# A change to a kernel

A Trainium2 kernel in raw Bass. Each change is traced through the code before it is run; then its result is given, and at the end why.

## The inputs

From the reference program:

~~~python
D_MODEL = 1024
BATCH = 1
SEQ = 512
DEPTH = 2
N_MIXERS = 2
N_A = (DEPTH + 1) // 2
N_B = DEPTH // 2
HG_EXPAND = 128
HG_HEADS = D_MODEL // 128
HG_FDIM = HG_HEADS * HG_EXPAND
HG_VDIM = D_MODEL // HG_HEADS
HG_CHUNK = 64
FOX_HEAD_DIM = 64
FOX_HEADS = D_MODEL // FOX_HEAD_DIM
FOX_BLOCK = 128
D_FF = 4 * D_MODEL
N_MOD = 6
EPS = 1e-6
kernel_name = "hybrid_hgrn2_fox_adaln_block"
_drawn_inputs = setup_inputs
def setup_inputs(seed: int = 0) -> dict:
    key = jax.random.key(seed)
    ks = jax.random.split(key, 20)
    D, F = D_MODEL, HG_FDIM
    nrm = jax.random.normal
    return {
        "x": nrm(ks[0], (BATCH, SEQ, D), jnp.float32),
        "c": nrm(ks[1], (BATCH, D), jnp.float32),
        "w_mod": nrm(ks[2], (DEPTH, D, N_MOD * D), jnp.float32) * (0.5 * D ** -0.5),
        "b_mod": nrm(ks[3], (DEPTH, N_MOD * D), jnp.float32) * 0.02,
        "norm1_w": 1.0 + 0.05 * nrm(ks[4], (DEPTH, D), jnp.float32),
        "norm2_w": 1.0 + 0.05 * nrm(ks[5], (DEPTH, D), jnp.float32),
        "hg_w_in": nrm(ks[6], (N_A, D, 2 * F + 2 * D), jnp.float32) * D ** -0.5,
        "hg_w_out": nrm(ks[7], (N_A, D, D), jnp.float32) * D ** -0.5,
        "hg_lb": 0.5 * nrm(ks[8], (DEPTH + 1, F), jnp.float32),
        "hg_gn_w": 1.0 + 0.05 * nrm(ks[9], (N_A, HG_VDIM), jnp.float32),
        "fox_w_in": nrm(ks[10], (N_B, D, 4 * D + FOX_HEADS), jnp.float32) * D ** -0.5,
        "fox_b_f": jax.random.uniform(ks[11], (N_B, FOX_HEADS), jnp.float32, 1.0, 4.0),
        "fox_qn_w": 1.0 + 0.05 * nrm(ks[12], (N_B, FOX_HEAD_DIM), jnp.float32),
        "fox_kn_w": 1.0 + 0.05 * nrm(ks[13], (N_B, FOX_HEAD_DIM), jnp.float32),
        "fox_w_out": nrm(ks[14], (N_B, D, D), jnp.float32) * D ** -0.5,
        "mlp_w1": nrm(ks[15], (DEPTH, D, D_FF), jnp.float32) * D ** -0.5,
        "mlp_w2": nrm(ks[16], (DEPTH, D_FF, D), jnp.float32) * D_FF ** -0.5,
        "final_w": 1.0 + 0.05 * nrm(ks[17], (D,), jnp.float32),
    }
def setup_inputs(seed=0):
    import zlib
    import numpy as np
    out = dict(_drawn_inputs(seed))
    spreads = {}
    factors = {'norm1_w': 3.949,
     'hg_lb': 8.0,
     'hg_gn_w': 4.854,
     'fox_qn_w': 21.494,
     'fox_kn_w': 8.0,
     'norm2_w': 4.5}
    for name, (base, spread) in spreads.items():
        noise = np.random.default_rng([zlib.crc32(name.encode()), seed]).standard_normal(out[name].shape)
        drawn = base * np.exp(spread * noise) if base else spread * noise
        out[name] = __import__('jax').numpy.asarray(drawn.astype(out[name].dtype))
    for name, factor in factors.items():
        out[name] = (out[name] * factor).astype(out[name].dtype)
    return out
~~~

## The kernel

This version passes the check below. Parts that the changes do not touch are left out, as marked.

~~~python
import numpy as np
import concourse.bass as bass
import concourse.mybir as mybir
from concourse.alu_op_type import AluOpType as ALU
from contextlib import ExitStack
F32 = mybir.dt.float32
F32R = mybir.dt.float32r
BF16 = mybir.dt.bfloat16
U8 = mybir.dt.uint8
ACT = mybir.ActivationFunctionType
AX = mybir.AxisListType
P = 128
T = 512
TT = T // P
D = 1024
KT = D // P
EPS = 1e-6
HEADS = 16
DH = 64
GROUPS = 4
GH = 2
FH = 4
GW = D // GROUPS
FF = 4 * D
HALF = FF // 2 // P
Q_IN, Q_OUT, Q_MLP = 0, 8, 10
LAYER_QUADS = 26
# ... lines 28 to 33 left out
def build(nc, x_t, c_row, stream, mod_rows, w_forget, params, out_t):
    keep = ExitStack()
    with keep:
        def sem(name):
            return keep.enter_context(nc.semaphore(name))
        def sb(name, shape, dt, ctx=keep):
# ... lines 40 to 47 left out
        small = sb("small", [P, 64], F32)
        dots = sb("dots", [P, 4], F32)
        qkw = sb("qkw", [P, 1], F32)
        ident = sb("ident", [P, P], F32)
# ... lines 52 to 57 left out
        den = sb("den", [P, 64], F32)
        meand = sb("meand", [P, 2], F32)
        scr = [sb(f"scr{i}", [P, T], F32) for i in range(2)]
        sqb = sb("sqb", [P, T], F32)
        acc = sb("acc", [P, T], F32)
# ... lines 63 to 76 left out
        y0 = [sb(n, [P, KT, T], F32R, hg) for n in ("y0hi", "y0lo")]
# ... lines 78 to 82 left out
        wfs = [sb(n, [P, D], F32R, mlp0) for n in ("wfhi", "wflo")]
# ... lines 84 to 86 left out
        qkt = [sb(n, [P, TT, GW], F32, fox) for n in ("qt", "kt")]
        qkT = [sb(n, [P, 4, T], F32, fox) for n in ("qT", "kT")]
        vt = sb("vt", [P, TT, 2 * GW], F32, fox)
        gs = sb("gs", [P, 2, T], F32, fox)
        ot = sb("ot", [P, TT, GW], F32, fox)
        prob = sb("prob", [P, 2, T], F32, fox)
        pT = sb("pT", [P, 2, T], F32, fox)
        fb = sb("fb", [P, 2 * FH, T], F32, fox)
        h2 = [sb(n, [P, KT, T], F32R, fox) for n in ("h2hi", "h2lo")]
        y1 = [sb(n, [P, KT, T], F32R, fox) for n in ("y1hi", "y1lo")]
# ... lines 97 to 102 left out
        ps = [keep.enter_context(nc.psum_tensor(f"bank{i}", [P, T], F32)) for i in range(8)]
        raw_in = [sem(f"raw_in{i}") for i in range(4)]
        w_hi, w_lo = sem("w_hi"), sem("w_lo")
        pe_blk = sem("pe_blk")
# ... lines 107 to 118 left out
        x_sq, x_upd = sem("x_sq"), sem("x_upd")
        x_acc = sem("x_acc")
        n_sum, n_var, n_rst, n_dg, n_bc = (sem(n) for n in ("n_sum", "n_var", "n_rst", "n_dg", "n_bc"))
        h_t, h_hi, h_lo = (sem(n) for n in ("h_t", "h_hi", "h_lo"))
        ev_q, ev_f, ev_v, ev_g = (sem(n) for n in ("ev_q", "ev_f", "ev_v", "ev_g"))
# ... lines 124 to 128 left out
        y_t, y_hi, y_lo = (sem(n) for n in ("y_t", "y_hi", "y_lo"))
        ff_r, ff_sq, ff_hi, ff_lo = (sem(n) for n in ("ff_r", "ff_sq", "ff_hi", "ff_lo"))
        f_w, f_wl, f_pe, f_ln, f_out, f_dram = (
            sem(n) for n in ("f_w", "f_wl", "f_pe", "f_ln", "f_out", "f_dram"))
        f_bc = [sem(f"f_bc{i}") for i in range(2)]
        fx_q, fx_v, fx_g = (sem(n) for n in ("fx_q", "fx_v", "fx_g"))
        fss = sem("fss")
        f_var, f_rst, f_nrm, f_tr, f_te = (sem(n) for n in ("f_var", "f_rst", "f_nrm", "f_tr", "f_te"))
        s_pe, s_ns, s_p, s_tr, s_pt, s_pv, s_rd, s_o = (
            sem(n) for n in ("s_pe", "s_ns", "s_p", "s_tr", "s_pt", "s_pv", "s_rd", "s_o"))
        ot_tr = sem("ot_tr")
        fy_t, fy_hi, fy_lo = (sem(n) for n in ("fy_t", "fy_hi", "fy_lo"))
        out_t_ready, out_done = sem("out_t_ready"), sem("out_done")
        NORM_SQ = [1, 2, 4, 5, 7]
        UPD = [0, KT, 3 * KT, 4 * KT]
        NORM_BANKS = [ps[2:4]] + [ps[6:8]] * 4
        DG = [sqb, acc]
        UNITS = FH * TT
        full = [[i] for i in range(10)] + [[10, 11], [12, 13], [14, 15]]
        HALVES = [full] * (GROUPS - 1) + [[[0], [1], [2], [3]] + [[]] * 9]
# ... lines 149 to 155 stand in the diff
        def col(t, i):
            return t[:, bass.ds(i, 1)]
# ... lines 158 to 164 stand in the diff
            sp.dma_start(par[:, :], params).then_inc(par_in, 16)
            sp.dma_start(cb[:, :], c_row.partition_broadcast(P)).then_inc(c_in, 16)
            sp.dma_start(x[:, :, :], x_t).then_inc(x_in, 16)
            def first_rows(k):
                rows = mod_rows[0:2 * KT].rearrange("(h m) p k -> p h m k", h=2)
                sp.dma_start(modf[:, :, :].rearrange("p (h m) k -> p h m k", h=2)[:, :, k, :],
                             rows[:, :, k, :]).then_inc(modf_in[k], 16)
            def weight(quad, j):
                sp.dma_start(raw[:, j, :], stream[bass.ds(quad * 4 + j, 1)].rearrange("b p n -> (b p) n")
# ... lines 174 to 191 left out
            def both(first, end, ahead):
                with sp.Fori(first, end) as q:
# ... lines 194 to 197 left out
            def alone(first, end):
                with sp.Fori(first, end) as q:
# ... lines 200 to 213 left out
        def _(act):
            def hi_ahead(quad, j):
                act.wait_ge(pe_blk, quad * 4 + j + 1)
                act.wait_ge(raw_in[j], quad * 16 + 32)
                S.activation(whi[:, j, :], raw[:, j, :], ACT.Copy).then_inc(w_hi, 1)
            def norm(n, h, shift, first=False):
                for k in range(KT):
                    act.wait_ge(h_t, n * KT + k + 1)
                    S.activation(h[0][:, k, :], scr[k % 2][:, :], ACT.Identity,
                                 bias=mod[:, shift + k:shift + k + 1]).then_inc(h_hi, 1)
            act.wait_ge(c_in, 16)
            S.activation(cb[:, :], cb[:, :], ACT.Silu).then_inc(cact, 1)
            act.wait_ge(lb_mx, 1)
            S.activation(lbc[:, 24:48], lbc[:, 0:24], ACT.Exp).then_inc(lb_ex, 1)
            act.wait_ge(x_in, 16)
            for k in range(KT):
                if k:
                    act.wait_ge(x_acc, k)
                S.activation(sqb[:, :], x[:, k, :], ACT.Square).then_inc(x_sq, 1)
            for j in range(4):
                act.wait_ge(raw_in[j], 16)
                S.activation(whi[:, j, :], raw[:, j, :], ACT.Copy).then_inc(w_hi, 1)
            norm(0, h0, SH1)
            def hg_dense(s, b):
# ... lines 238 to 240 left out
                act.wait_ge(pe_blk, n + 1)
                if b < 2:
                    S.activation(hgate[:, j, :], ps[6 + j][:, :], ACT.Silu).then_inc(ev_g, 1)
                elif b < 4:
                    if g >= 2:
                        act.wait_ge(y_t, 2 * (g - 2) + 2)
                    S.activation(hq[:, at, :], ps[4 + j][:, :], ACT.Silu).then_inc(ev_q, 1)
                elif b < 6:
                    S.activation(hf[:, at, :], ps[6 + j][:, :], ACT.Sigmoid)
                    S.activation(hk[:, at, :], ps[6 + j][:, :], ACT.Sigmoid, scale=-1.0).then_inc(ev_f, 1)
                elif b == 7:
                    for i in range(2):
                        S.activation(hv[:, 2 * i:2 * i + 2, GW * (g % 2):GW * (g % 2) + GW],
                                     ps[4 + i][:, :].rearrange("p (t v) -> p t v", v=GW), ACT.Copy).then_inc(ev_v, 1)
                hi_ahead(n // 4, n % 4)
            def hg_core(s, slot):
                p0 = 2 * (s % 2)
                if slot == 9:
                    for j in range(GH):
                        act.wait_ge(lvl, 20 * s + 18 + 2)
                        S.activation(hf[:, p0 + j, :], ps[j][:, :], ACT.Copy)
                        S.activation(hk[:, p0 + j, 256:512], ps[2][:, 256 * j:256 * j + 256], ACT.Copy).then_inc(off, 1)
                elif slot == 10:
                    for j in range(GH):
                        act.wait_ge(o_pe, 2 * s + j + 1)
                        S.activation(hk[:, p0 + j, :], ps[3 - j][:, :], ACT.Square)
                        S.activation(hq[:, p0 + j, :], ps[3 - j][:, :], ACT.Copy).then_inc(o_ev, 1)
                elif slot == 12:
                    for j in range(GH):
                        act.wait_ge(y_t, 2 * s + j + 1)
                        S.activation(y0[0][:, 2 * s + j, :], scr[j][:, :], ACT.Copy).then_inc(y_hi, 1)
            for b in range(2, 8):
                hg_dense(-1, b)
            for s in range(GROUPS):
                for slot, ends in enumerate(ENDS[s]):
                    hg_core(s, slot)
                    for b in ends:
                        hg_dense(s, b)
            def residual(quads, q0, per, sq0, first):
                def body(q, last):
                    for j in range(4):
                        if not last:
                            hi_ahead(q0 + q, j)
                        if j % per == per - 1:
                            n = q * (4 // per) + j // per
                            act.wait_ge(x_upd, sq0 + n + 1)
                            act.wait_ge(x_acc, sq0 + n + KT)
                            S.activation(sqb[:, :], tile(x, n), ACT.Square).then_inc(x_sq, 1)
                n_loop = quads - (1 if first else 0)
                with act.Fori(0, n_loop) as q:
                    body(q, False)
                if first:
                    body(quads - 1, True)
            def mlp(layer, a, n_norm, h, sq0):
                base = layer * LAYER_QUADS + Q_MLP
                for half in range(2):
                    with act.Fori(0, 4) as q:
                        for j in range(4):
                            act.wait_ge(pe_blk, (q + base + 8 * half) * 4 + j + 1)
# ... lines 300 to 302 left out
                            S.activation(scr[j % 2][:, :], ps[j][:, :], ACT.Relu).then_inc(ff_r, 1)
                            hi_ahead(q + base + 8 * half, j)
                            act.wait_ge(ff_sq, ff_n + 1)
                            S.activation(tile(a[0], q * 4 + j), scr[j % 2][:, :], ACT.Copy).then_inc(ff_hi, 1)
                    residual(4, base + 8 * half + 4, 2, sq0 + KT * half, layer == 1 and half == 1)
            residual(2, Q_OUT, 1, 0, False)
# ... lines 309 to 311 left out
            S.activation(wfs[0][:, :], wf[:, :], ACT.Copy).then_inc(f_w, 1)
            norm(2, h2, 48 + SH1)
            act.wait_ge(f_pe, 1)
            S.activation(sqb[:, :], ps[0][:, :], ACT.Abs, bias=par[:, C_BF:C_BF + 1]).then_inc(ac, 1)
            act.wait_ge(ac, 1)
            S.activation(sqb[:, :], sqb[:, :], ACT.Exp, scale=-1.0).then_inc(ac, 1)
            act.wait_ge(ac, 2)
# ... lines 319 to 325 stand in the diff
                              fscr[FH * g:FH * g + FH, :].partition_broadcast(P)).then_inc(f_bc[g % 2], 16)
            def fox_dense(s, b):
                n = 4 * L + 6 + 8 * s + b
                g = s + 1
                act.wait_ge(pe_blk, n + 1)
                if b < 2:
                    S.activation(gs[:, b, :], ps[6 + b][:, :], ACT.Sigmoid).then_inc(fx_g, 1)
                elif b in (3, 5):
# ... lines 334 to 343 stand in the diff
                elif b == 7:
                    for i in range(2):
# ... lines 346 to 385 stand in the diff
            mlp(1, a1, 3, h3, 4 * KT)
        @block.gpsimd
        def _(pool):
            G.memset(ident[:, :], 0.0).then_inc(gp, 1)
            G.memset(mhalf[:, :], -0.5).then_inc(gp, 1)
            G.memset(ones[:, :], 1.0)
# ... lines 392 to 394 left out
            G.affine_select(out=ident[:, :], in_=ident[:, :], compare_op=ALU.not_equal, fill=1.0,
                            base=0, pattern=[[-1, P]], channel_multiplier=1).then_inc(gp, 1)
            pool.wait_ge(gp, 3)
            G.tensor_copy(identb[:, :], ident[:, :]).then_inc(gp, 1)
# ... lines 399 to 405 left out
            for lv in range(MASKED):
                pool.wait_ge(gp, n)
                if lv:
                    m = 1 << (lv - 1)
                    nb = P // (2 * m)
                    v = scr[1][:, 0:P].rearrange("p (b h m) -> p b h m", h=2, m=m)
# ... lines 412 to 420 left out
                    G.tensor_copy(masks[:, lv, :], scr[1][:, 0:P]).then_inc(gp, 1)
                    n += 4
            pool.wait_ge(gp, n)
            G.memset(scr[1][:, 0:1], 0.0).then_inc(masked, 1)
# ... lines 425 to 427 left out
            def root(ready, ready_at, n, done, at=0):
                pool.wait_ge(ready, ready_at)
                G.tensor_tensor(rst[:, at:at + n], ssq[:, at:at + n], mhalf[:, 0:n], ALU.pow).then_inc(done, 1)
            root(n_var, 1, TT, n_rst)
# ... lines 432 to 437 left out
            for s in range(GROUPS):
                p0 = 2 * (s % 2)
                for slot, ends in enumerate(ENDS[s]):
                    if 1 <= slot < SPLITS - 1:
                        m = 1 << (slot - 1)
                        shape = [P, T // (2 * m), m]
                        for j in range(GH):
                            kv = hk[:, p0 + j, :].rearrange("p (b h m) -> p b h m", h=2, m=m)
                            tv = hf[:, p0 + j, :].rearrange("p (b h m) -> p b h m", h=2, m=m)
                            pool.wait_ge(lvl, 20 * s + 2 * slot + j + 1)
# ... lines 448 to 450 left out
                            if not last:
                                pool.wait_ge(kread, 14 * s + 2 * (slot - 1) + j + 1)
                                pool.wait_ge(qup, 18 * s + 2 * slot + j + 1)
# ... lines 454 to 467 left out
            L = LAYER_QUADS
# ... lines 469 to 483 left out
        def _(pe):
            def split(quad, j):
                pe.wait_ge(w_hi, quad * 4 + j + 1)
                pe.wait_ge(w_lo, quad * 4 + j + 1)
            def product(out, w, k, hh, first, last):
                wh, wl = whi[:, w, P * k:P * k + P], wlo[:, w, P * k:P * k + P]
                PE.matmul(out, wh, hh[0], start=first, stop=False)
                PE.matmul(out, wh, hh[1], start=False, stop=False)
                return PE.matmul(out, wl, hh[0], start=False, stop=last)
            def feature_block(quad, j, bank, h, k0=0, first=True, last=True):
                split(quad, j)
                for k in range(KT):
                    mm = product(ps[bank][:, :], j, k, [h[0][:, k0 + k, :], h[1][:, k0 + k, :]],
                                 first and k == 0, last and k == KT - 1)
                mm.then_inc(pe_blk, 1)
            def norm(n):
                sums, spread = NORM_BANKS[n]
                pe.wait_ge(x_acc, KT * NORM_SQ[n])
                for t in range(TT):
                    mm = PE.matmul(sums[:, t:t + 1], cols(acc, t), meand[:, 0:1], start=True, stop=True)
                mm.then_inc(n_sum, 1)
                pe.wait_ge(n_dg, n + 1)
                for t in range(TT):
                    mm = PE.matmul(cols(spread, t), ones[:, :], cols(sqb, t), start=True, stop=True)
                mm.then_inc(n_bc, 1)
            pe.wait_ge(consts, 1)
            norm(0)
            def half_feature(n, half, bank, h):
                if half == 0:
                    split(n // 4, n % 4)
                for k in range(4 * half, 4 * half + 4):
                    mm = product(ps[bank][:, :], n % 4, k, [h[0][:, k, :], h[1][:, k, :]], k == 0, k == KT - 1)
                if half:
                    mm.then_inc(pe_blk, 1)
            def quarter_token(n, quarter, bank, h):
# ... lines 519 to 521 left out
                for k in (2 * quarter, 2 * quarter + 1):
                    w0 = slice(GW * (k % 4), GW * (k % 4) + GW)
                    for t in range(TT):
# ... lines 525 to 528 left out
                        mm = PE.matmul(o, hh, wlo[:, j, w0], start=False, stop=k == KT - 1, skip_group_check=True)
                if quarter % 2:
                    mm.then_inc(pe_blk, 1)
            def hg_half(s, i):
                b, half = i // 2, i % 2
                n, g, j = 6 + 8 * s + b, s + 1, b % 2
                if half == 0:
                    if b < 2:
                        pe.wait_ge(ev_f, 2 * s + j + 1)
                    elif b < 4 and g:
                        pe.wait_ge(ev_v, 2 * (g - 1) + 2)
                    elif b in (4, 5) and g:
                        pe.wait_ge(ev_g, 2 * s + j + 1)
# ... lines 542 to 547 left out
            def together(jobs, h, ready):
                for k in range(KT):
                    pe.wait_ge(h_lo, ready + k + 1)
                    for quad, j, bank in jobs:
                        if k == 0:
                            split(quad, j)
                        mm = product(ps[bank][:, :], j, k, [h[0][:, k, :], h[1][:, k, :]], k == 0, k == KT - 1)
                        if k == KT - 1:
                            mm.then_inc(pe_blk, 1)
# ... lines 557 to 559 left out
            def hg_core(s, slot):
                p0 = 2 * (s % 2)
                for j in range(GH):
                    kk, qq = hk[:, p0 + j, :], hq[:, p0 + j, :]
                    if slot < SPLITS:
                        lv = slot
# ... lines 566 to 575 left out
                        if lv < MASKED:
                            for t in range(TT):
                                mm = PE.matmul(cols(ps[j], t), cols(kk, t), cols(qq, t), start=True, stop=True)
                        elif lv == 8:
                            PE.matmul(cols(ps[j], 0), cols(kk, 0), cols(qq, 1), start=True, stop=True)
                            mm = PE.matmul(cols(ps[j], 3), cols(kk, 2), cols(qq, 3), start=True, stop=True)
                        else:
                            PE.matmul(ps[j][:, 128:384], cols(kk, 0), qq[:, 256:512], start=True, stop=True)
                            mm = PE.matmul(ps[2][:, 256 * j:256 * j + 256], cols(kk, 1), qq[:, 256:512],
                                           start=True, stop=True)
                        mm.then_inc(lvl, 1)
                    elif slot == 10:
                        pe.wait_ge(off, 2 * s + GH)
                        if j == 0:
                            pe.wait_ge(ev_v, 2 * s + 2)
                        o, at = ps[3 - j], p0 + j
                        v = [hv[:, t, P * at:P * at + P] for t in range(TT)]
                        f_, k_ = hf[:, at, :], hk[:, at, :]
                        parts = [(0, P, v[0], cols(adiag[:, j, :], 0)), (P, T, v[0], f_[:, 0:384]),
                                 (256, T, v[1], k_[:, 256:512]), (384, T, v[2], f_[:, 384:512])]
                        parts += [(P * t, P * t + P, v[t], cols(adiag[:, j, :], t)) for t in range(1, TT)]
                        for i, (a, b, lhs, rhs) in enumerate(parts):
                            mm = PE.matmul(o[:, a:b], lhs, rhs, start=i == 0, stop=i == len(parts) - 1,
                                           skip_group_check=True)
                        mm.then_inc(o_pe, 1)
                    elif slot == 11:
                        pe.wait_ge(o_ev, 2 * s + j + 1)
                        for t in range(TT):
                            mm = PE.matmul(ps[0][:, 4 * j + t:4 * j + t + 1], cols(kk, t), meand[:, 1:2],
                                           start=True, stop=True)
                        if j == GH - 1:
                            mm.then_inc(g_sum, 1)
                    else:
                        pe.wait_ge(g_dg, 2 * s + j + 1)
# ... lines 610 to 627 stand in the diff
                    first = 0
                    if half == 0:
                        if layer:
                            pe.wait_ge(ff_r, 32 * layer)
                        together([(base, j, j) for j in range(2)], h, KT * n)
                        for j in range(2, 4):
                            feature_block(base, j, j, h)
                        first = 1
                    with pe.Fori(first, 4) as q:
                        for j in range(4):
                            pe.wait_ge(ff_r, q * 4 + (32 * layer + 16 * half + j - 3))
                            feature_block(q + base + 8 * half, j, j, h)
                    with pe.Fori(0, 4) as q:
                        for j in range(4):
                            if j % 2 == 0:
                                pe.wait_ge(x_upd, q * 2 + (UPD[2 * layer + 1] + KT * half + j // 2 - 1))
                            if j < 2:
# ... lines 645 to 664 stand in the diff
                if half == 0:
                    if b < 2:
                        pe.wait_ge(fx_q, 4 * s + 4)
                    elif b == 2 and g:
                        pe.wait_ge(fx_v, 2 * g)
                    elif b == 4 and g:
                        pe.wait_ge(fx_g, 2 * g)
                    elif b == 6:
                        pe.wait_ge(fx_q, 4 * g + 2)
                if b < 2:
# ... lines 675 to 694 stand in the diff
                          start=True, stop=False, skip_group_check=True)
                PE.matmul(o[:, n - P:n], identb[:, :], causal[:, :],
                          start=False, stop=True, skip_group_check=True).then_inc(s_pe, 1)
            def transposes(s, u):
# ... lines 699 to 705 stand in the diff
            def values(s, u):
                a, i = divmod(u, TT)
                pe.wait_ge(s_pt, UNITS * s + u + 1)
                if i == 0:
                    pe.wait_ge(s_o, FH * s + a)
                    pe.wait_ge(fy_t, 2 * s)
                v0 = GW * (s % 2) + DH * a
                for t in range(i + 1):
                    mm = PE.matmul(ps[2][:, DH * i:DH * i + DH], cols(pT[:, u % 2, :], t),
                                   vt[:, t, v0:v0 + DH], start=t == 0, stop=t == i)
                mm.then_inc(s_pv, 1)
            def turn_o(s):
                pe.wait_ge(s_o, FH * s + FH)
                for f in range(2):
# ... lines 720 to 731 stand in the diff
                    if u + 1 < UNITS:
                        scores(s, u + 1)
# ... lines 734 to 751 stand in the diff
        @block.vector
        def _(dve):
            chain = [0]
            def link(ins):
                chain[0] += 1
                ins.then_inc(dv, 1)
# ... lines 758 to 760 left out
            def diagonals(dst, roots):
                return V.tensor_tensor(dst.rearrange("p (t q) -> p t q", q=P),
                                       ident[:, :].unsqueeze(1).broadcast_to([P, TT, P]),
                                       roots.unsqueeze(2).broadcast_to([P, TT, P]), ALU.mult)
            def root_of_x(n):
                dve.wait_ge(n_sum, n + 1)
                eps_var(NORM_BANKS[n][0][:, 0:TT], TT).then_inc(n_var, 1)
                dve.wait_ge(n_rst, n + 1)
                diagonals(sqb[:, :], rst[:, 0:TT]).then_inc(n_dg, 1)
                dve.wait_ge(n_bc, n + 1)
            def t_of(n, k, gain0):
                if n * KT + k >= 2:
                    dve.wait_ge(h_lo, n * KT + k - 1)
                V.scalar_tensor_tensor(out=scr[k % 2][:, :], in0=x[:, k, :], scalar=gain[:, gain0 + k:gain0 + k + 1],
                                       in1=NORM_BANKS[n][1][:, :], op0=ALU.mult, op1=ALU.mult).then_inc(h_t, 1)
            def lower(n, k, h, shift):
                dve.wait_ge(h_hi, n * KT + k + 1)
                V.scalar_tensor_tensor(out=h[1][:, k, :], in0=scr[k % 2][:, :],
                                       scalar=mod[:, shift + k:shift + k + 1],
                                       in1=h[0][:, k, :].bitcast(F32), op0=ALU.add,
                                       op1=ALU.subtract).then_inc(h_lo, 1)
# ... lines 782 to 788 left out
            def modulation(mq, j):
# ... lines 790 to 793 left out
                V.tensor_tensor_reduce(out=mring[:, s, :], in0=mring[:, s, :], in1=cb[:, :], scale=1.0, scalar=0.0,
                                       op0=ALU.mult, op1=ALU.add, accum_out=dots[:, j:j + 1]).then_inc(mod_used, 1)
# ... lines 796 to 809 left out
            link(V.tensor_tensor(small[:, 0:8], lb[0], lb[1], ALU.max))
# ... lines 811 to 833 left out
            for k in range(KT):
# ... lines 835 to 837 left out
                V.tensor_tensor(acc[:, :], acc[:, :], sqb[:, :], ALU.add).then_inc(x_acc, 1)
# ... lines 839 to 859 left out
            def hg_core(s, slot):
                p0 = 2 * (s % 2)
                lv, m = slot, 1 << max(slot - 1, 0)
                for j in range(GH):
                    q, f = hq[:, p0 + j, :], hf[:, p0 + j, :]
                    if slot < SPLITS - 1:
                        dve.wait_ge(lvl, 20 * s + 2 * lv + j + 1)
                        bank = ps[j][:, :].rearrange("p (t q) -> p t q", q=P)
                        ad = adiag[:, j, :].rearrange("p (t q) -> p t q", q=P)
                        if lv == 0:
                            V.tensor_tensor(q, q, f, ALU.mult).then_inc(qup, 1)
                            V.tensor_tensor(ad, bank, ident[:, :].unsqueeze(1).broadcast_to([P, TT, P]),
# ... lines 872 to 877 left out
                        if lv < MASKED:
                            V.copy_predicated(ad, masks[:, lv, :].unsqueeze(1).broadcast_to([P, TT, P]),
                                              bank).then_inc(sel, 1)
                    elif slot == 10:
                        dve.wait_ge(o_ev, 2 * s + j + 1)
                        dve.wait_ge(ev_g, 2 * s + j + 1)
                        V.tensor_tensor(hgate[:, j, :], hgate[:, j, :], q, ALU.mult).then_inc(hgo, 1)
                if slot == 11:
# ... lines 886 to 890 left out
                elif slot == 12:
                    for j in range(GH):
                        dve.wait_ge(g_bc, 2 * s + j + 1)
                        dve.wait_ge(hgo, 2 * s + j + 1)
                        if s:
                            dve.wait_ge(y_lo, 2 * s + j - 1)
                        V.scalar_tensor_tensor(out=scr[j][:, :], in0=hgate[:, j, :], scalar=par[:, C_GN:C_GN + 1],
                                               in1=ps[1 + 2 * j][:, :], op0=ALU.mult, op1=ALU.mult).then_inc(y_t, 1)
                    for j in range(GH):
                        half_y(2 * s + j, scr[j], y_hi, y_lo, y0)
            for b in range(2, 8):
                hg_dense(-1, b)
            for s in range(GROUPS):
                for slot, ends in enumerate(ENDS[s]):
                    hg_core(s, slot)
                    for b in ends:
                        hg_dense(s, b)
            def residual(quads, q0, per, gate, upd0, start_at):
                link(V.memset(acc[:, :], 0.0))
                def add(n, base):
                    dve.wait_ge(x_sq, n + (base + 1))
                    dve.wait_ge(x_acc, n + base)
                    V.tensor_tensor(acc[:, :], acc[:, :], sqb[:, :], ALU.add).then_inc(x_acc, 1)
# ... lines 914 to 920 stand in the diff
                        if per == 2 and start_at is not None:
                            for s in range(2):
                                modulation(q + start_at, j + s)
                        add(n, upd0 + KT)
            def mlp(layer, a, gate, upd0):
                base = layer * LAYER_QUADS + Q_MLP
                for half in range(2):
                    with dve.Fori(0, 4) as q:
                        for j in range(4):
                            n = q * 4 + (32 * layer + 16 * half + j)
                            dve.wait_ge(ff_r, n + 1)
                            V.tensor_tensor(scr[j % 2][:, :], scr[j % 2][:, :], scr[j % 2][:, :], ALU.mult).then_inc(ff_sq, 1)
# ... lines 933 to 935 left out
                            V.tensor_tensor(tile(a[1], q * 4 + j), scr[j % 2][:, :], tile(a[0], q * 4 + j).bitcast(F32),
                                            ALU.subtract).then_inc(ff_lo, 1)
                    residual(4, base + 8 * half + 4, 2, gate, upd0 + KT * half,
# ... lines 939 to 942 left out
            residual(2, Q_OUT, 1, G1, 0, None)
# ... lines 944 to 950 left out
            V.tensor_tensor(wfs[1][:, :], wf[:, :], wfs[0][:, :].bitcast(F32), ALU.subtract).then_inc(f_wl, 1)
            norm(2, h2, 2 * KT, 48 + SH1)
            dve.wait_ge(f_pe, 1)
            link(V.memset(acc[:, :], 1.0))
            dve.wait_ge(ac, 1)
            link(V.tensor_scalar(scr[0][:, :], ps[0][:, :], par[:, C_BF:C_BF + 1], 0.0, ALU.add, ALU.min))
            dve.wait_ge(f_ln, 1)
            link(V.tensor_tensor(scr[1][:, :], sqb[:, :], scr[0][:, :], ALU.subtract))
            V.tensor_tensor_scan(out=acc[:, :], data0=acc[:, :], data1=scr[1][:, :], initial=0.0,
                                 op0=ALU.mult, op1=ALU.add).then_inc(f_out, 1)
            def sums(g, w):
# ... lines 962 to 968 stand in the diff
                                ALU.mult, ALU.add).then_inc(f_var, 1)
            def normed(g, w):
                dve.wait_ge(f_rst, 2 * g + w + 1)
                for i in range(2):
                    v = qkt[w][:, 2 * i:2 * i + 2, :].rearrange("p t (a d) -> p (t a) d", d=DH)
                    V.tensor_tensor(v, v, rst[:, 16 * w + 8 * i:16 * w + 8 * i + 8].unsqueeze(2).broadcast_to([P, 8, DH]),
                                    ALU.mult).then_inc(f_nrm, 1)
            def scored(c):
                dve.wait_ge(s_pe, c + 1)
                if c >= 2:
                    dve.wait_ge(s_p, c - 1)
            def biased(s, u):
                a, i = divmod(u, TT)
                n, c = P * (i + 1), UNITS * s + u
                V.tensor_tensor_reduce(out=scr[u % 2][:, 0:n], in0=ps[bank_of(s, u, 0)][:, 0:n],
                                       in1=fb[:, FH * (s % 2) + a, 0:n], scale=-1.0, scalar=3e38,
                                       op0=ALU.add, op1=ALU.min, accum_out=small[:, c:c + 1]).then_inc(s_ns, 1)
            def turned(s, u):
                n, c = P * (u % TT + 1), UNITS * s + u
                dve.wait_ge(s_tr, c + 1)
                if c >= 2:
                    dve.wait_ge(s_pv, c - 1)
                V.tensor_copy(pT[:, u % 2, 0:n], ps[bank_of(s, u, 1)][:, 0:n]).then_inc(s_pt, 1)
            def head_out(s, a):
                c = UNITS * s + TT * a
                dve.wait_ge(s_pv, c + TT)
                V.reciprocal(rst[:, 32 + 4 * a:36 + 4 * a], den[:, c:c + TT]).then_inc(s_rd, 1)
# ... lines 996 to 998 left out
                V.tensor_tensor(ot[:, :, DH * a:DH * a + DH],
                                ps[2][:, 0:TT * DH].rearrange("p (t d) -> p t d", d=DH),
                                rst[:, 32 + 4 * a:36 + 4 * a].unsqueeze(2).broadcast_to([P, TT, DH]),
                                ALU.mult).then_inc(s_o, 1)
            def gated(s):
                for f in range(2):
                    dve.wait_ge(ot_tr, 2 * s + f + 1)
                    dve.wait_ge(fx_g, 2 * s + 2)
                    V.tensor_tensor((acc, sqb)[f][:, :], ps[2 + f][:, :], gs[:, f, :], ALU.mult).then_inc(fy_t, 1)
            def y_lower(s):
                for f in range(2):
                    half_y(2 * s + f, (acc, sqb)[f], fy_hi, fy_lo, y1)
# ... lines 1011 to 1013 left out
            for s in range(GROUPS):
                dve.wait_ge(f_bc[s % 2], 16 * (s // 2 + 1))
                scored(UNITS * s)
                V.memset(dots[:, 0:1], 0.0)
                biased(s, 0)
                for u in range(UNITS):
                    if u + 1 < UNITS:
                        scored(UNITS * s + u + 1)
                    turned(s, u)
                    if u + 1 < UNITS:
                        biased(s, u + 1)
                    if s and u == 0:
                        gated(s - 1)
                    if s and u == 1:
                        y_lower(s - 1)
                    if u % TT == 1 and u > TT:
# ... lines 1030 to 1038 stand in the diff
            y_lower(GROUPS - 1)
            dve.wait_ge(fy_lo, KT)
            residual(2, LAYER_QUADS + Q_OUT, 1, 48 + G1, 3 * KT, None)
            norm(3, h3, 3 * KT, 48 + SH2)
            mlp(1, a1, 48 + G2, 4 * KT)
            root_of_x(4)
            for k in range(KT):
# ... lines 1046 to 1048 left out
def _laid_out(i):
    def feature_block(w, n):
        return w[:, P * n:P * n + P].reshape(KT, P, P).transpose(1, 0, 2).reshape(P, D)
# ... lines 1052 to 1056 left out
    for layer in range(2):
        def gate_blocks(g):
            w = (hg_in, fox_in)[layer]
            return [feature_block(w, 24 + 2 * g + j) for j in range(2)]
        for g in range(GROUPS):
            if g:
                blocks += gate_blocks(g - 1)
            if layer == 0:
                for part in (0, 1):
                    blocks += [feature_block(hg_in, 8 * part + 2 * g + j) for j in range(2)]
# ... lines 1067 to 1070 left out
        blocks += gate_blocks(GROUPS - 1)
        w_out = i["hg_w_out" if layer == 0 else "fox_w_out"][0]
        blocks += [feature_block(w_out, n) for n in range(KT)]
        w1, w2 = i["mlp_w1"][layer], i["mlp_w2"][layer]
        for half in range(2):
            blocks += [feature_block(w1, HALF * half + n) for n in range(HALF)]
            for n in range(KT):
                for s in range(2):
                    k0 = D * (2 * half + s)
                    blocks.append(feature_block(w2[k0:k0 + D], n))
# ... lines 1081 to 1086 left out
    bias = np.zeros((P, 1), np.float32)
    bias[0:HEADS, 0] = i["fox_b_f"][0]
    twice = [np.concatenate([i[n][0], i[n][0]])[:, None] for n in ("fox_qn_w", "fox_kn_w")]
    params = np.concatenate(
        [columns(i["norm1_w"].reshape(-1)), columns(i["norm2_w"].reshape(-1)), columns(i["final_w"]),
         columns(i["hg_lb"].reshape(-1)), i["hg_gn_w"][0][:, None], *twice, bias,
         columns(i["b_mod"].reshape(-1))], axis=1)
    x_t = np.ascontiguousarray(i["x"][0].T).reshape(KT, P, T).transpose(1, 0, 2)
    return {"x_t": x_t, "c_row": i["c"], "stream": stream, "mod_rows": mod_rows,
            "w_forget": feature_block(gate, 0), "params": params}
# ... lines 1097 to 1110 left out
~~~

## The check

Each version is built for the chip and then run in the instruction-level simulator with its race detector on. The run must end, and the outputs must be finite and agree with the reference within bounds. A version can fail by a data race, a semaphore race, a deadlock, NaN or inf, wrong values, a read of memory that it has not written, or a refusal by the build. The simulator fills memory that was never written with NaN and refuses most reads of bytes that still belong to an earlier tile. The race detector takes semaphore waits and drains, with what follows from them, as order. Queue order serves between TensorE's matmuls and transposes, except in the row-tile case below; on another engine it does not order a compute instruction's write after an earlier compute instruction's read, whatever the distance. It also counts as data races, when nothing orders them, two engines on one PSUM bank and 32-partition quadrant, reads included; two matmuls from different row tiles of one tiling mode into one bank and quadrant; and two Pool instructions in which different Q7 cores both read or both write the same 16 partitions, the cores being counted from each operand's start partition. A wait on an engine's compute instruction covers its earlier compute instructions. Most reads of SBUF or PSUM bytes last written under another tensor's name are refused, padding included.

## Change 1, to the kernel above

~~~diff
--- before.py
+++ after.py
@@ -149,7 +149,12 @@
         ENDS = [[[i // 2 for i in slot if i % 2] for slot in step] for step in HALVES]
         FHALVES = [[[u] for u in range(UNITS)]] * (GROUPS - 1) + [[[0], [1], [2], [3]] + [[]] * (UNITS - 4)]
         FENDS = [[[i // 2 for i in slot if i % 2] for slot in step] for step in FHALVES]
-        TURN_Q = 12
+        TURNS = {12: (0, 0), 13: (0, 1), 15: (1, 0)}
+        TURN_LAST = 2
+        TURNED = 7
+        EARLY = KT - KT // GROUPS
+        HPIECES = [0, 0, 0, 0, 2, 2, 2, 2, 2, 2, 4, 4, 4]
+        FPIECES = [0, 0, 0, 0] + [1, 1, 1, 1, 1, 1, 1, 1, 1, 2, 2, 2]
         V, S, G, PE = nc.vector, nc.scalar, nc.gpsimd, nc.tensor
         def tile(t, i):
             return t[:, bass.ds(i, 1), :].rearrange("p o n -> p (o n)")
@@ -158,7 +163,7 @@
         def cols(t, i):
             return t[:, P * i:P * (i + 1)]
         def bank_of(s, u, what):
-            return what + (4 if s == GROUPS - 1 and u % 2 and what < 2 else 0)
+            return 3 if s == GROUPS - 1 and what == 0 and u % 2 and u >= TURNED else what
         block = keep.enter_context(nc.Block())
         @block.sync
         def _(sp):
@@ -319,7 +324,6 @@
             S.activation(sqb[:, :], sqb[:, :], ACT.Ln, bias=1.0).then_inc(f_ln, 1)
             act.wait_ge(f_out, 1)
             act.dma_start(fscr, acc[0:HEADS, :]).then_inc(f_dram, 16)
-            act.wait_ge(f_dram, 16)
             L = LAYER_QUADS
             def forget(g):
                 act.dma_start(fb[:, FH * (g % 2):FH * (g % 2) + FH, :],
@@ -334,10 +338,11 @@
                     w = (b - 3) // 2
                     for i in range(2):
                         c = 4 * g + 2 * w + i
-                        act.wait_ge(fss, c)
+                        if c > 1:
+                            act.wait_ge(fss, c - 1)
                         if g:
                             act.wait_ge(f_tr, 4 * (g - 1) + 2 * w + 2)
-                        S.activation(sqb[:, :], ps[4 + 2 * w + i][:, :], ACT.Square)
+                        S.activation((sqb, acc)[i][:, :], ps[4 + 2 * w + i][:, :], ACT.Square)
                         S.activation(qkt[w][:, 2 * i:2 * i + 2, :],
                                      ps[4 + 2 * w + i][:, :].rearrange("p (t v) -> p t v", v=GW),
                                      ACT.Copy).then_inc(fx_q, 1)
@@ -346,40 +351,43 @@
                         S.activation(vt[:, 2 * i:2 * i + 2, GW * (g % 2):GW * (g % 2) + GW],
                                      ps[4 + i][:, :].rearrange("p (t v) -> p t v", v=GW), ACT.Copy).then_inc(fx_v, 1)
                 hi_ahead(n // 4, n % 4)
-            def turned_out(g, w):
+            def turned_out(g, w, f):
                 scale = (qkw[:, 0:1], par[:, C_KN:C_KN + 1])[w]
-                for f in range(2):
-                    act.wait_ge(f_tr, 4 * g + 2 * w + f + 1)
-                    S.activation(qkT[w][:, 2 * (g % 2) + f, :], ps[3][:, :], ACT.Copy, scale=scale).then_inc(f_te, 1)
+                act.wait_ge(f_tr, 4 * g + 2 * w + f + 1)
+                S.activation(qkT[w][:, 2 * (g % 2) + f, :], ps[3][:, :], ACT.Copy, scale=scale).then_inc(f_te, 1)
             def y_upper(s):
                 for f in range(2):
                     act.wait_ge(fy_t, 2 * s + f + 1)
                     S.activation(y1[0][:, 2 * s + f, :], (acc, sqb)[f][:, :], ACT.Copy).then_inc(fy_hi, 1)
+            fox_dense(-1, 2)
+            act.wait_ge(f_dram, 16)
             forget(0)
-            for b in range(2, 8):
+            for b in range(3, 8):
                 fox_dense(-1, b)
-            turned_out(0, 0)
-            turned_out(0, 1)
+                if b in (5, 6):
+                    turned_out(0, 0, b - 5)
+            turned_out(0, 1, 0)
             for s in range(GROUPS):
                 if s + 1 < GROUPS:
                     if s >= 1:
                         act.wait_ge(s_ns, UNITS * s)
                     forget(s + 1)
-                for u in range(UNITS):
+                for u in range(UNITS + 1):
                     n, c = P * (u % TT + 1), UNITS * s + u
-                    act.wait_ge(s_ns, c + 1)
-                    if c >= 2:
-                        act.wait_ge(s_tr, c - 1)
-                    S.activation(prob[:, u % 2, 0:n], scr[u % 2][:, 0:n], ACT.Exp, scale=-1.0,
-                                 bias=small[:, c:c + 1], accum_out=den[:, c:c + 1]).then_inc(s_p, 1)
+                    if u < UNITS:
+                        act.wait_ge(s_ns, c + 1)
+                        if c >= 2:
+                            act.wait_ge(s_tr, c - 1)
+                        S.activation(prob[:, u % 2, 0:n], scr[u % 2][:, 0:n], ACT.Exp, scale=-1.0,
+                                     bias=small[:, c:c + 1], accum_out=den[:, c:c + 1]).then_inc(s_p, 1)
                     if s and u == 1:
                         y_upper(s - 1)
-                    if s + 1 < GROUPS and u == TURN_Q + 1:
-                        turned_out(s + 1, 0)
-                    for b in FENDS[s][u]:
+                    if u == TURN_LAST + 1:
+                        turned_out(s, 1, 1)
+                    for b in FENDS[s][u - 1] if u else []:
                         fox_dense(s, b)
-                if s + 1 < GROUPS:
-                    turned_out(s + 1, 1)
+                    if s + 1 < GROUPS and u - 1 in TURNS:
+                        turned_out(s + 1, *TURNS[u - 1])
             y_upper(GROUPS - 1)
             residual(2, L + Q_OUT, 1, 3 * KT, False)
             norm(3, h3, 48 + SH2)
@@ -610,18 +618,34 @@
                         for t in range(TT):
                             mm = PE.matmul(cols(ps[1 + 2 * j], t), ones[:, :], cols(DG[j], t), start=True, stop=True)
                         mm.then_inc(g_bc, 1)
+            def w_out_begin(quad, y, first, end):
+                for i in range(first, end):
+                    j, k = divmod(i, EARLY)
+                    if k == 0:
+                        split(quad, j)
+                    product(ps[4 + j][:, :], j, k, [y[0][:, k, :], y[1][:, k, :]], k == 0, False)
+            def w_out(quad, y, y_done, upd0):
+                pe.wait_ge(*y_done)
+                for j in range(4):
+                    for k in range(EARLY, KT):
+                        mm = product(ps[4 + j][:, :], j, k, [y[0][:, k, :], y[1][:, k, :]], False, k == KT - 1)
+                    mm.then_inc(pe_blk, 1)
+                for j in range(4):
+                    pe.wait_ge(x_upd, upd0 + j + 1)
+                    feature_block(quad + 1, j, 4 + j, y)
+            done = 0
             for s in range(GROUPS):
                 for slot, halves in enumerate(HALVES[s]):
                     hg_core(s, slot)
                     for i in halves:
                         hg_half(s, i)
-            def w_out(quad, y, y_done, upd0):
-                pe.wait_ge(*y_done)
-                with pe.Fori(0, 2) as q:
-                    for j in range(4):
-                        pe.wait_ge(x_upd, q * 4 + (upd0 + j - 3)) if upd0 + j - 3 > 0 else (
-                            pe.wait_ge(x_upd, q * 4))
-                        feature_block(q + quad, j, j, y)
+                    if s == GROUPS - 1 and HPIECES[slot]:
+                        if done == 0:
+                            pe.wait_ge(y_lo, EARLY)
+                            pe.wait_ge(ev_g, 2 * GROUPS)
+                            pe.wait_ge(ev_v, 2 * GROUPS)
+                        w_out_begin(Q_OUT, y0, done, done + HPIECES[slot])
+                        done += HPIECES[slot]
             def mlp(layer, h, a, n):
                 base = layer * LAYER_QUADS + Q_MLP
                 for half in range(2):
@@ -645,20 +669,11 @@
                                 pe.wait_ge(ff_lo, 32 * layer + 16 * half + KT * (j + 1))
                             feature_block(q + base + 8 * half + 4, j, 4 + j // 2, a, k0=KT * (j % 2),
                                           first=j % 2 == 0, last=j % 2 == 1)
-            w_out(Q_OUT, y0, (y_lo, 8), 0)
+            w_out(Q_OUT, y0, (y_lo, KT), 0)
             norm(1)
             mlp(0, h1, a0, 1)
             norm(2)
-            pe.wait_ge(f_wl, 1)
-            for k in range(KT):
-                pe.wait_ge(h_lo, 2 * KT + k + 1)
-                wh, wl = cols(wfs[0], k), cols(wfs[1], k)
-                PE.matmul(ps[0][:, :], wh, h2[0][:, k, :], start=k == 0, stop=False)
-                PE.matmul(ps[0][:, :], wh, h2[1][:, k, :], start=False, stop=False)
-                mm = PE.matmul(ps[0][:, :], wl, h2[0][:, k, :], start=False, stop=k == KT - 1)
-            mm.then_inc(f_pe, 1)
             L = LAYER_QUADS
-            pe.wait_ge(f_out, 1)
             def fox_half(s, i):
                 b, half = i // 2, i % 2
                 n, g = 4 * L + 6 + 8 * s + b, s + 1
@@ -675,20 +690,21 @@
                     half_feature(n, half, 6 + b, h2)
                 else:
                     quarter_token(n, (i - 4) % 4, (4, 6, 4)[(b - 2) // 2], h2)
-            def turn(g, w):
+            def turn(g, w, f):
                 pe.wait_ge(f_nrm, 4 * g + 2 * w + 2)
-                for f in range(2):
-                    if g or w or f:
-                        pe.wait_ge(f_te, 4 * g + 2 * w + f)
-                    for t in range(TT):
-                        mm = PE.transpose(cols(ps[3], t), cols(qkt[w][:, t, :], f), ident[:, :])
-                    mm.then_inc(f_tr, 1)
+                if g or w or f:
+                    pe.wait_ge(f_te, 4 * g + 2 * w + f)
+                for t in range(TT):
+                    mm = PE.transpose(cols(ps[3], t), cols(qkt[w][:, t, :], f), ident[:, :])
+                mm.then_inc(f_tr, 1)
             def scores(s, u):
                 a, i = divmod(u, TT)
                 r, f = DH * (a % 2), 2 * (s % 2) + a // 2
                 c = UNITS * s + u
+                if u == TURNED:
+                    pe.wait_ge(f_te, 4 * s + 4)
                 if c >= 1:
-                    pe.wait_ge(s_ns, c if s < GROUPS - 1 or u < 2 else c - 1)
+                    pe.wait_ge(s_ns, c if s < GROUPS - 1 or u < TURNED else c - 1)
                 n = P * (i + 1)
                 o = ps[bank_of(s, u, 0)]
                 PE.matmul(o[:, 0:n], qkT[0][r:r + DH, f, P * i:P * i + P], qkT[1][r:r + DH, f, 0:n],
@@ -699,7 +715,7 @@
                 c = UNITS * s + u
                 pe.wait_ge(s_p, c + 1)
                 if c >= 1:
-                    pe.wait_ge(s_pt, c if s < GROUPS - 1 or u < 2 else c - 1)
+                    pe.wait_ge(s_pt, c)
                 for t in range(u % TT + 1):
                     mm = PE.transpose(cols(ps[bank_of(s, u, 1)], t), cols(prob[:, u % 2, :], t), ident[:, :])
                 mm.then_inc(s_tr, 1)
@@ -720,12 +736,26 @@
                     for t in range(TT):
                         mm = PE.transpose(cols(ps[2 + f], t), cols(ot[:, t, :], f), ident[:, :])
                     mm.then_inc(ot_tr, 1)
-            for i in range(4, 16):
+            pe.wait_ge(f_wl, 1)
+            for kk in range(KT // 2):
+                pe.wait_ge(h_lo, 2 * KT + 2 * kk + 2)
+                for k in (2 * kk, 2 * kk + 1):
+                    wh, wl = cols(wfs[0], k), cols(wfs[1], k)
+                    PE.matmul(ps[0][:, :], wh, h2[0][:, k, :], start=k == 0, stop=False)
+                    PE.matmul(ps[0][:, :], wh, h2[1][:, k, :], start=False, stop=False)
+                    mm = PE.matmul(ps[0][:, :], wl, h2[0][:, k, :], start=False, stop=k == KT - 1)
+                if kk == KT // 2 - 1:
+                    mm.then_inc(f_pe, 1)
+                fox_half(-1, 4 + kk)
+            for i in range(8, 16):
                 fox_half(-1, i)
-            turn(0, 0)
-            turn(0, 1)
+                if i in (11, 13):
+                    turn(0, 0, (i - 11) // 2)
+            turn(0, 1, 0)
+            pe.wait_ge(f_out, 1)
+            done = 0
             for s in range(GROUPS):
-                pe.wait_ge(f_te, 4 * s + 4)
+                pe.wait_ge(f_te, 4 * s + 3)
                 pe.wait_ge(fx_v, 2 * s + 2)
                 scores(s, 0)
                 for u in range(UNITS):
@@ -734,18 +764,25 @@
                     transposes(s, u)
                     for i in FHALVES[s][u]:
                         fox_half(s, i)
+                    if s == GROUPS - 1 and FPIECES[u]:
+                        if done == 0:
+                            pe.wait_ge(fy_lo, EARLY)
+                            pe.wait_ge(fx_g, 2 * GROUPS)
+                        w_out_begin(L + Q_OUT, y1, done, done + FPIECES[u])
+                        done += FPIECES[u]
                     if s and u == 0:
                         turn_o(s - 1)
                     if u >= 1:
                         values(s, u - 1)
-                    if s + 1 < GROUPS and u == TURN_Q:
-                        turn(s + 1, 0)
+                    if u == TURN_LAST:
+                        turn(s, 1, 1)
+                    if s + 1 < GROUPS and u in TURNS:
+                        turn(s + 1, *TURNS[u])
                 values(s, UNITS - 1)
-                if s + 1 < GROUPS:
-                    turn(s + 1, 1)
-                else:
-                    turn_o(s)
-            w_out(L + Q_OUT, y1, (fy_lo, 8), UPD[2])
+            w_out_begin(L + Q_OUT, y1, done, done + 4)
+            turn_o(GROUPS - 1)
+            w_out_begin(L + Q_OUT, y1, done + 4, 4 * EARLY)
+            w_out(L + Q_OUT, y1, (fy_lo, KT), UPD[2])
             norm(3)
             mlp(1, h3, a1, 3)
             norm(4)
@@ -914,7 +951,7 @@
                 with dve.Fori(0, quads) as q:
                     for j in range(0, 4, per):
                         n = q * (4 // per) + j // per
-                        bank = j if per == 1 else 4 + j // 2
+                        bank = 4 + j // per
                         dve.wait_ge(pe_blk, (q + q0) * 4 + j + per)
                         V.scalar_tensor_tensor(out=tile(x, n), in0=ps[bank][:, :], scalar=col(mod, n + gate),
                                                in1=tile(x, n), op0=ALU.mult, op1=ALU.add).then_inc(x_upd, 1)
@@ -962,7 +999,7 @@
                 for i in range(2):
                     dve.wait_ge(fx_q, 4 * g + 2 * w + i + 1)
                     V.tensor_reduce(out=ssq[:, 16 * w + 8 * i:16 * w + 8 * i + 8],
-                                    in_=sqb[:, :].rearrange("p (a d) -> p a d", d=DH), axis=AX.X,
+                                    in_=(sqb, acc)[i][:, :].rearrange("p (a d) -> p a d", d=DH), axis=AX.X,
                                     op=ALU.add).then_inc(fss, 1)
                 dve.wait_ge(fss, 4 * g + 2 * w + 2)
                 V.tensor_scalar(ssq[:, 16 * w:16 * w + 16], ssq[:, 16 * w:16 * w + 16], 1.0 / DH, EPS,
@@ -1030,9 +1067,9 @@
                         head_out(s, u // TT - 1)
                     if s + 1 < GROUPS:
                         for w in range(2):
-                            if u == 7 + 4 * w:
+                            if u == 8 + 4 * w:
                                 sums(s + 1, w)
-                            if u == 9 + 4 * w:
+                            if u == 10 + 4 * w:
                                 normed(s + 1, w)
                 head_out(s, FH - 1)
             gated(GROUPS - 1)
~~~

### Trace

1. Hunks in order.
   - Constants: `TURNS`, `TURN_LAST`, `TURNED`, `EARLY` = 6, `HPIECES`, `FPIECES`.
   - `bank_of`: in the last group, odd scores from u = 7 use bank 3; transposes stay in bank 1.
   - ACT: `f_dram` wait later; squares go to sqb and acc alternately under `fss`; `turned_out` per half; loop of 17 trips with dense work one trip later.
   - PE: `w_out_begin`/`w_out` on banks 4-7; forget-gate product interleaved with `fox_half`; `turn` per half; `f_out` wait later; `scores` and `transposes` waits changed.
   - DVE: residual bank `4 + j // per`; `sums` reads sqb or acc; sums at u = 8, 12 and normed at u = 10, 14.

2. Piece counts. `HPIECES` gives 6·2 + 3·4 = 24 = 4·EARLY. `FPIECES` gives 9·1 + 3·2 = 15, then 19, then 24. In `divmod(i, 6)`, every j gets k = 0..5 with start only at k = 0. `w_out` adds k = 6, 7 with start False and stop at 7, and posts `pe_blk` for j = 0..3 in order. Each sum is whole and sits alone in its own bank.

3. Are banks 4-7 free when the hg pieces begin? The gates of group 3 leave banks 6 and 7 with `ev_g` 8, and v of group 3 leaves 4 and 5 with `ev_v` 8. PE waits for both at slot 4, after its own halves 0-3. `y_lo` ≥ 6 covers y0 rows 0..5. ACT reaches `hg_dense(3, 1)` at slot 3, with no earlier need of slot-4 PE work. Blocks 32..35 need the weight split made when blocks 28..31 finish. Blocks 30 and 31 are group 3's gates, so `hi_ahead` supplies j = 2, 3 without a cycle. Part of the `w_lo` code is left out.

4. Fox pieces at s = 3, u = 4: `fy_lo` ≥ 6 comes from `y_lower(2)` at DVE u = 1. `fx_g` 8 comes from `fox_dense(3, 1)`, now in ACT trip 4 since `FENDS[3][3]` = [1]. That trip first needs s_ns of unit 4, already met, and `pe_blk` from PE u = 3. There is no cycle. Banks 4 and 5 were emptied by fx_v 8, waited for at the group's start (2·3 + 2).

5. `w_out` second quad: `x_upd` ≥ upd0 + j + 1 means DVE has read bank 4+j of the first quad. DVE reads `4 + j // per`, that is 4..7 for per = 1 and 4, 4+1 at j = 0, 2 for per = 2, as before. norm then overwrites banks 6 and 7 after `x_acc` of all updates, which follows x_sq and x_upd. For mlp, the first `x_upd` wait is 7 for bank 4, whose last reader was update 5. It holds.

6. Early fox halves. kk = 0 waits h_lo 18, and `fox_half(-1, 4)` uses k = 0, 1; kk = 1 waits 20 for k = 2, 3; i = 6, 7 use k = 4..7 after 22 and 24. They write banks 4 and 5, whose last DVE readers are covered by norm(2)'s x_acc 32. Do banks 6 and 7 collide with norm(2)? i = 8 follows the wait for h_lo 24, after the last `t_of` read of bank 7. The `f_pe` increment is attached before `fox_half`. Blocks 0..3 of the layer were split ahead; block 4 (i = 12) needs ACT's `fox_dense(-1, 2)`, which runs after f_out, and f_pe is already posted by then.

7. Can bank 0 be overwritten while the gate path reads it? `pe.wait_ge(f_out, 1)` stands before `scores(0, 0)`; f_out follows the DVE read and `f_ln`, which follows ACT's Abs. Bank 3 for `turn(0,0,0)` was last used by mlp(0), already evacuated.

8. acc as square scratch. The first write at c = 1 has no fss wait. acc holds the scan result, read by the ACT-issued DMA to fscr; `act.wait_ge(f_dram, 16)` precedes b = 3, and `fox_dense(-1, 2)` writes only whi. For sqb at c = 0, f_out covers the DVE read. At c = 2, fss ≥ 1 releases sqb; at c = 3, fss ≥ 2 releases acc; at c = 4, fss ≥ 3 again sqb. One producer, parity right, and DVE reads `(sqb, acc)[i]` to match.

9. acc against `gated`. gated(s-1) writes acc at DVE u = 0, and ACT and DVE read it at u = 1. ACT's own earlier read in `y_upper` is not ordered by its queue before the Square in trip 8. The chain is fy_hi → `half_y` → `biased(s, 8)` → `act.wait_ge(s_ns, c + 1)`, so it is ordered, and it covers the DVE reads as well. In the other direction, gated(s) follows DVE's own wait on fss 4g + 4.

10. Turn schedule for g = s+1. Q: PE i = 7 at u = 7, ACT squares trip 8, DVE sums u = 8, normed u = 10, turn u = 12 and 13, ACT trips 13 and 14. K: i = 11, trip 12, sums 12, normed 14, turn(…,1,0) at u = 15, ACT trip 16. The second K half is turned at u = 2 of the next group and evacuated in ACT trip 3. PE u = 13 waits f_te 4g + 1, posted in trip 13 after exp(13), which PE does not block. qkt[1] is rewritten in trip 12 only after f_tr 4s + 4, given at u = 2. Startup turns after i = 11, 13 and 15 pair with ACT b = 5, 6, 7. Pool's root order and DVE's first sums calls are left out, but the roots only need squares of b = 3 and b = 5, finished by then.

11. Does bank 3 collide at `turn(s, 1, 1)`, u = 2, with DVE's gated(s-1)? The turn itself waits only f_nrm and f_te. PE's `scores(s, 3)` in the same trip waits s_ns 16s + 3, biased(s, 2), issued after gated(s-1). Ordered. turn_o(s-1) at u = 0 writes bank 3 after f_te 4s + 3, the last evacuation.

12. Missing qkT half at a group's start: the wait is now 4s + 3. Units 0..7 use heads 0 and 1, f index 0. `scores(s, 7)` waits f_te 4s + 4, before unit 8 reads the other half.

13. Double-banked scores at s = 3: u = 7 into bank 3 has f_te 16; u = 8 into bank 0 waits s_ns 48 + 7, so biased(6) is done; u = 9 into bank 3 waits 48 + 8, biased(7). The final turn_o writes bank 3 after s_o 16, behind biased(15) on DVE. Transposes wait s_pt c, exact for the single bank 1.

14. gs: dense b = 0 now writes in ACT trip 2, behind s_ns of unit 2 and so behind gated(s-1). vt in trip 16 is behind head_out of the former group by the same chain.

15. No fault was found. The riskiest new access is ACT's Square into acc, closed by `act.wait_ge(f_dram, 16)` at the start and by `act.wait_ge(s_ns, c + 1)` with the `fss` parity afterwards. The remaining doubt is the left-out Pool and DVE start-up order, which could only matter as a deadlock. The forecast is a pass.

Verdict before the run: it passes the check (chance of passing: 86 in 100).

### Result

The version passed the check.

## Why change 1 passed

A near version failed with a data race:

~~~text
PsumBankConflict: PSUM bank conflict (core 0): DVE READ(bank3) and the earlier PE WRITE(bank3) both use PSUM bank 3, partitions 0-31, and nothing orders them: the earlier instruction is PE instruction #4917 and engine DVE is only synchronized with PE instructions through #4899.
Prior Instruction I-7445 :  PE Matmult out=[dt.float32@bank3_set+384:[[512, 128], [1, 128]]] in=[dt.float32@ident_set:[[128, 128], [1, 128]], dt.float32@kt_set+896:[[1024, 128], [1, 128]]] start_tensor_calc=True stop_tensor_calc=True is_transpose=True tile_size=(128, 128) tile_position=(0, 0)  update:S[f_tr]++1
[cut]
~~~

From that version to this one:

~~~diff
--- before.py
+++ after.py
@@ -152,4 +152,5 @@
         TURNS = {12: (0, 0), 13: (0, 1), 15: (1, 0)}
         TURN_LAST = 2
+        TURNED = 7
         EARLY = KT - KT // GROUPS
         HPIECES = [0, 0, 0, 0, 2, 2, 2, 2, 2, 2, 4, 4, 4]
@@ -163,5 +164,5 @@
             return t[:, P * i:P * (i + 1)]
         def bank_of(s, u, what):
-            return 3 if s == GROUPS - 1 and what == 0 and u % 2 and u > 2 else what
+            return 3 if s == GROUPS - 1 and what == 0 and u % 2 and u >= TURNED else what
         block = keep.enter_context(nc.Block())
         @block.sync
@@ -701,8 +702,8 @@
                 r, f = DH * (a % 2), 2 * (s % 2) + a // 2
                 c = UNITS * s + u
-                if u == TT * 2:
+                if u == TURNED:
                     pe.wait_ge(f_te, 4 * s + 4)
                 if c >= 1:
-                    pe.wait_ge(s_ns, c if s < GROUPS - 1 or u < 3 else c - 1)
+                    pe.wait_ge(s_ns, c if s < GROUPS - 1 or u < TURNED else c - 1)
                 n = P * (i + 1)
                 o = ps[bank_of(s, u, 0)]
~~~

The tightest place is bank 3 in the last group. `turn(s, 1, 1)` writes it at `u == TURN_LAST`, and ACT empties it in `turned_out(s, 1, 1)`. Odd scores then use the same bank.

With `TURNED = 7`, the first is `scores(3, 7)`. PE first passes `pe.wait_ge(f_te, 4 * s + 4)`, value 16, so ACT's copy of that turn has finished. DVE's read follows through `s_pe`.

The near version used bank 3 for `u > 2`. At trip 2 PE issued `scores(3, 3)` into bank 3, then the turn, which waits only `f_nrm` and `f_te`. Nothing held the turn behind DVE's read in `biased(3, 3)`, and the turn would also overwrite scores not yet read. The message fits: the PE write is a transpose of `kt_set+896` (3·256 + 128, so second half, t = 3) that updates `f_tr`. From #4899 to #4917 are 18 instructions: 12 in the half block, 2 in `values`, 4 transposes. So #4899 is likely the last of `transposes(3, 2)`, which `turned` waited for. The DVE read is likely `biased(3, 3)`.

Its `c - 1` wait at u = 3 (s_ns 50) does not reach `gated(2)`'s bank 3 read, but that read was covered: `values(3, 0)`, in trip 1, had already waited for `fy_t` 6.

The rule, two engines on one bank and quadrant, is in the message and the PSUM page.

On a chip. No chip run of this version is shown, and a pass in the simulator leaves that open.

The trace in hindsight. The forecast was right. Step 13 decided it: `scores(3, 7)` into bank 3 comes after f_te 16. Step 11 covers the other neighbour: `scores(s, 3)` waits s_ns 16s + 3, 51 in the last group, so `biased(3, 2)` and the earlier `gated(2)` are finished. Step 12 explains the same f_te wait by the qkT half alone, but step 13 supplies its bank role.

Step 15 ranks Square into acc as riskiest; the near run shows that bank 3 sharing was the tighter place, though steps 11 and 13 had closed it.

Steps 3 and 10 rested partly on left-out lines (the `w_lo` split, Pool's root order, DVE's first `sums`). The pass settles the start-up deadlock doubt in the simulator.

To carry over. When a change gives a PSUM bank a second use in a pipelined loop, list every PE write into it in issue order, and check that each waits for the reader of the previous use, including a write issued between a score's matmul and its read.
